# A change to a kernel

A Trainium2 kernel in raw Bass for eight cores. Each change is traced through the code before it is run; then its result is given, and at the end why.

## The inputs

From the reference program:

~~~python
D_MODEL = 1024
BATCH = 8
SEQ = 2048
DEPTH = 1
MIX_WIDTH = D_MODEL
CONV_WIDTH = MIX_WIDTH // 2
CONV_K = 3
RET_WIDTH = MIX_WIDTH - CONV_WIDTH
RET_HEADS = 4
RET_HEAD_DIM = RET_WIDTH // RET_HEADS
RET_CHUNK = 128
ROPE_BASE = 10000.0
N_IN_COLS = 3 * CONV_WIDTH + 4 * RET_WIDTH
D_FF = -(-8 * D_MODEL // (3 * 256)) * 256
DN_ALPHA = float((2 * DEPTH) ** 0.25)
DN_BETA = float((8 * DEPTH) ** -0.25)
LN_EPS = 1e-5
N_MOD = 6
def setup_inputs(seed: int = 0) -> dict:
    key = jax.random.key(seed)
    ks = jax.random.split(key, 16)
    d = D_MODEL
    f32 = jnp.float32
    x = jax.random.normal(ks[0], (BATCH, SEQ, d), f32)
    c = jax.random.normal(ks[1], (BATCH, d), f32)
    ada_w = jax.random.normal(ks[2], (DEPTH, d, N_MOD * d), f32) * d ** -0.5
    ada_b = jax.random.normal(ks[3], (DEPTH, N_MOD * d), f32) * 0.01
    w_in = jax.random.normal(ks[4], (DEPTH, d, N_IN_COLS), f32) * d ** -0.5
    v_lo = 3 * CONV_WIDTH + 2 * RET_WIDTH
    w_in = w_in.at[:, :, v_lo:v_lo + RET_WIDTH].multiply(DN_BETA)
    conv_w = jax.random.normal(ks[5], (DEPTH, CONV_K, CONV_WIDTH), f32) * CONV_K ** -0.5
    w_out = jax.random.normal(ks[6], (DEPTH, MIX_WIDTH, d), f32) * MIX_WIDTH ** -0.5 * DN_BETA
    ln1_g = 1.0 + 0.01 * jax.random.normal(ks[7], (DEPTH, d), f32)
    ln1_b = 0.01 * jax.random.normal(ks[8], (DEPTH, d), f32)
    w_gate = jax.random.normal(ks[9], (DEPTH, d, D_FF), f32) * d ** -0.5
    w_up = jax.random.normal(ks[10], (DEPTH, d, D_FF), f32) * d ** -0.5
    w_down = jax.random.normal(ks[11], (DEPTH, D_FF, d), f32) * D_FF ** -0.5 * DN_BETA
    ln2_g = 1.0 + 0.01 * jax.random.normal(ks[12], (DEPTH, d), f32)
    ln2_b = 0.01 * jax.random.normal(ks[13], (DEPTH, d), f32)
    return {"x": x, "c": c, "ada_w": ada_w, "ada_b": ada_b, "w_in": w_in,
            "conv_w": conv_w, "w_out": w_out, "ln1_g": ln1_g, "ln1_b": ln1_b,
            "w_gate": w_gate, "w_up": w_up, "w_down": w_down,
            "ln2_g": ln2_g, "ln2_b": ln2_b}
~~~

## The kernel

This version passes the check below. Parts that the changes do not touch are left out, as marked.

~~~python
import contextlib
import numpy as np
import ml_dtypes
import concourse.bass as bass
import concourse.mybir as mybir
from concourse.bass_utils import run_bass_kernel_spmd
F32 = mybir.dt.float32
BF16 = mybir.dt.bfloat16
U8 = mybir.dt.uint8
AF = mybir.ActivationFunctionType
ALU = mybir.AluOpType
D = 1024
# ... lines 13 to 18 left out
HD = 128
L = 128
# ... lines 21 to 26 stand in the diff
        self.off = 0
        self.nbytes = nbytes
    def alloc(self, shape_free, dtype, at=None):
# ... lines 30 to 35 left out
        if len(shape_free) > 1:
            names = " ".join("d%d" % i for i in range(len(shape_free)))
# ... lines 38 to 68 stand in the diff
    k = 0
    def gu(gi, fi, b, li=None):
        nonlocal k
        P.append(("gu", k, len(loads) - 1 if li is None else li, gi, fi, b))
        k += 1
    for fi in range(3):
        loads.append((0, fi))
        gu(0, fi, 0)
# ... lines 77 to 85 stand in the diff
        gu(0, fi, 1)
        P.append(("aff", fi))
        P.extend(extra[fi])
    for fi in range(8):
        loads.append((0, fi))
        gu(0, fi, 2)
        P.append(("fold", fi))
# ... lines 93 to 95 left out
    for fi in range(7):
# ... lines 97 to 102 left out
    for fi in range(7):
# ... lines 104 to 107 left out
    for fi in range(7):
# ... lines 109 to 112 left out
    for fi in range(7):
# ... lines 114 to 119 left out
def build(S):
    NT = S // 128
# ... lines 122 to 161 left out
    gL4, vdec, eps4 = dec[:, 0:4], dec[:, 4:8], dec[:, 8:12]
    convw = A.alloc([4, 3], F32)
    halo = A.alloc([4, 2], F32)
# ... lines 165 to 169 left out
    modT = A.alloc([32], F32)
# ... lines 171 to 174 left out
    l1 = ln_bufs()
# ... lines 176 to 180 left out
    Cs = A.alloc([512], F32, at=LN0 + 4096)
# ... lines 182 to 192 left out
    hT = [A.alloc([8, 512], BF16) for i in range(2)]
# ... lines 194 to 199 left out
    ubuf = A.alloc([514], F32)
# ... lines 201 to 210 left out
    U32 = A.alloc([4, 128], F32)
    U16 = A.alloc([4, 128], BF16)
# ... lines 213 to 221 left out
    wgu.append(A.alloc([2, 8, 128], BF16, at=K0 + 32768))
# ... lines 223 to 225 left out
    adal = [adab[0], A.alloc([8, 512], BF16, at=Y0 - 8192)]
# ... lines 227 to 231 left out
    sg_t = [A.alloc([512], F32, at=Y0 + 24576 + 2048 * i) for i in range(4)] + [sg[n % 2] for n in range(4, NT)]
    ps = [nc.alloc_psum_tensor("ps%d" % i, [128, 512], F32).ap() for i in range(8)]
# ... lines 234 to 244 left out
    with contextlib.ExitStack() as st:
        s = {k: st.enter_context(nc.semaphore(k)) for k in names}
        d_ada = [s["d_ada%d" % i] for i in range(4)]
        d_win = [s["d_win%d" % i] for i in range(7)]
        d_rope = [s["d_rope%d" % i] for i in range(2)]
        d_xt = [s["d_xt%d" % i] for i in range(2)]
        d_wgu = [s["d_wgu%d" % i] for i in range(NW + 3)]
        d_wd = [s["d_wd%d" % i] for i in range(2)]
# ... lines 253 to 259 stand in the diff
        P, LOADS = ffn_order()
        GU = [p[2:] for p in P if p[0] == "gu"]
        AUX = {p: i for i, p in enumerate(q for q in P if q[0] in ("out", "h2", "dn"))}
# ... lines 263 to 273 left out
        def _(e):
            def mod_columns(w, bk, col):
# ... lines 276 to 279 left out
                ins.then_inc(s["pe_ada"], 1)
# ... lines 281 to 284 left out
            def proj_conv(j, i, bk):
                tb, cc = divmod(i, 4)
# ... lines 287 to 290 left out
            def proj_tok(n, j0, done):
                tb, t = divmod(n, 4)
# ... lines 293 to 298 left out
            def proj_first(t, j, bk):
                for kc in range(8):
                    ins = e.matmul(ps[bk], lhsT=hT[0][:, kc, t * 128:(t + 1) * 128], rhs=win[:, 3 + j, kc, :],
                                   start=(kc == 0), stop=(kc == 7))
                return ins
# ... lines 304 to 308 left out
            for i, blk in enumerate(ADA_FIRST):
                e.wait_ge(d_ada[i], 16)
# ... lines 311 to 313 left out
            e.wait_ge(s["act_h"], 4)
            e.wait_ge(s["dve_h"], 4)
            e.wait_ge(d_win[0], 16)
            for cc in range(4):
                proj_conv(0, cc, cc).then_inc(s["pe_c1"], 1)
            e.wait_ge(d_win[1], 16)
            for cc in range(4):
                proj_conv(1, cc, 4 + cc).then_inc(s["pe_c2"], 1)
            e.wait_ge(d_win[2], 16)
            for cc in range(4):
                e.wait_ge(s["act_cs"], cc + 1)
                proj_conv(2, cc, cc).then_inc(s["pe_c3"], 1)
            e.wait_ge(d_win[3], 16)
            for t in range(4):
                e.wait_ge(s["dve_u"], t + 1)
                proj_first(t, 0, 4 + t).then_inc(s["pe_qk"], 1)
            e.wait_ge(d_win[4], 16)
# ... lines 331 to 355 stand in the diff
                    e.wait_ge(s["dve_u"], it[1] + 1)
                if it[0] == "c3":
                    e.wait_ge(s["dve_yc"], it[1] + 1)
                if it[0] == "ada":
# ... lines 360 to 362 left out
                if it[0] == "h2":
                    e.wait_ge(s["act_h2"], it[1] + 1)
            def out_half(m, half, bk):
                tb, t = divmod(m, 4)
# ... lines 367 to 370 left out
            def h2_group(g, bk):
                tb, dc = divmod(g, 8)
# ... lines 373 to 375 left out
            def fill(it):
                bk = ring(it)
                ring_free(POS[it])
                if it[0] == "x":
                    e.wait_ge(s["d_x"], 64 * (it[1] // 8 + 1))
                    x_group(it[1] % 8, bk)
                elif it[0] == "ada":
                    j, blk = it[1], ADA_LATER[it[1]]
                    e.wait_ge(d_ada[j % 2], 16 * (j // 2 + 2))
                    if blk in VEC_COL:
                        mod_columns(adal[j % 2], bk, 0)
                    else:
                        e.wait_ge(s["act_sc"], 2)
                        for kc in range(8):
# ... lines 390 to 396 stand in the diff
                elif it[0] == "c3":
                    proj_conv(2, it[1], bk).then_inc(s["pe_c3"], 1)
                elif it[0] == "out":
                    e.wait_ge(s["pl_wout"], 8)
                    e.wait_ge(s["dve_yc"], 4 * (it[1] // 4 + 1))
                    e.wait_ge(s["act_yT"], it[1] + 1)
                    out_half(it[1], it[2], bk)
                elif it[0] == "h2":
                    e.wait_ge(s["act_x1"], 4 * (it[1] // 8 + 1))
                    h2_group(it[1], bk)
            def transpose_qk(n):
# ... lines 408 to 414 stand in the diff
                    ins = e.transpose(psb[5][:, j * 128:(j + 1) * 128], qk_t[n][:, j * 128:(j + 1) * 128], identb)
                ins.then_inc(s["pe_trqk"], 1)
            def scores(n):
                e.wait_ge(s["act_qkT"], n + 1)
                for h in range(4):
                    ins = e.matmul(ps[5][:, h * 128:(h + 1) * 128], lhsT=qkT[:, 4 + h, :], rhs=qkT[:, h, :], start=True, stop=True)
                ins.then_inc(s["pe_S"], 1)
# ... lines 422 to 428 stand in the diff
                    ins = e.matmul(ps[6][:, h * 128:(h + 1) * 128], lhsT=qk_t[n][:, 512 + h * 128:512 + (h + 1) * 128],
                                   rhs=v_t[n][:, h * 128:(h + 1) * 128], start=True, stop=True)
                ins.then_inc(s["pe_T"], 1)
            def transpose_y(n):
                e.wait_ge(s["pl_yret"], n + 1)
                e.wait_ge(s["dve_pm"], min(n + 2, NT))
                if n == NT - 1:
                    e.wait_ge(s["act_yT"], NT - 1)
                for h in range(4):
                    ins = e.transpose(psb[5][:, h * 128:(h + 1) * 128], yret[:, h * 128:(h + 1) * 128], identb)
                ins.then_inc(s["pe_try"], 1)
            def retention(n):
                e.wait_ge(s["dve_pm"], n + 1)
                if n < NT - 1:
                    e.wait_ge(s["dve_u32a"], n + 1)
                else:
                    e.wait_ge(s["act_v"], NT)
                    e.wait_ge(s["act_rn"], 4 * n)
                if n > 0:
                    e.wait_ge(s["act_u16"], n)
                for h in range(4):
                    o = ps[6][:, h * 128:(h + 1) * 128]
                    ins = e.matmul(o, lhsT=Pm[:, h, :], rhs=v_t[n][:, h * 128:(h + 1) * 128], start=True, stop=(n == 0))
# ... lines 452 to 476 stand in the diff
                e.wait_ge(d_wgu[w], wcount(li))
                if gi == 0:
                    e.wait_ge(s["act_h2"], 8 * (b + 1))
                if k == 1:
                    e.wait_ge(s["act_sg"], NT)
# ... lines 482 to 501 left out
            def down(gi, n, pb):
                tb, t = divmod(n, 4)
                ng = FF_GROUPS[gi][1] - FF_GROUPS[gi][0]
                e.wait_ge(s["dve_a"], a_done[gi, tb])
                e.wait_ge(s["pl_wd"], FF_GROUPS[gi][1])
                for half in range(2):
                    for fi in range(ng):
                        ins = e.matmul(ps[pb + half], lhsT=aT[:, tb, fi, t * 128:(t + 1) * 128],
# ... lines 510 to 527 stand in the diff
                    pair_free(AUX[p])
                if p[0] == "gu":
                    gate_up(p[1])
                elif p[0] == "out":
# ... lines 532 to 534 left out
                elif p[0] == "h2":
# ... lines 536 to 541 left out
        def _(e):
            e.wait_ge(s["d_c"], 16)
            e.activation(out=sc_bf, in_=c_s, func=AF.Silu).then_inc(s["act_sc"], 1)
            e.activation(out=sc_bc, in_=c_s.unsqueeze(2).to_broadcast([128, 8, 128]), func=AF.Silu).then_inc(s["act_sc"], 1)
            def h_evac(g, bk):
                tb, dc = divmod(g, 8)
                e.wait_ge(s["pe_x"], g + 1)
                e.activation(out=hT[tb % 2][:, dc, :], in_=ps[bk], func=AF.Identity,
                             bias=modT[:, dc:dc + 1], scale=modT[:, 8 + dc:9 + dc]).then_inc(s["act_h"], 1)
            e.wait_ge(s["dve_mod"], 2)
            for dc in range(4):
                h_evac(dc, dc + 1)
            for cc in range(4):
                e.wait_ge(s["pe_c1"], cc + 1)
                e.activation(out=Cs4[cc], in_=ps[cc], func=AF.Copy).then_inc(s["act_cs"], 1)
            def v_evac(n, bk):
                for h in range(4):
                    hs = slice(h * 128, (h + 1) * 128)
# ... lines 560 to 573 stand in the diff
                e.activation(out=R[m], in_=R[m], func=AF.Identity, bias=B["nmr"][:, 0:1],
                             scale=B["rstd"][:, 0:1]).then_inc(s["act_x1"], 1)
            def h2_evac(g, bk):
                tb, dc = divmod(g, 8)
                e.wait_ge(s["pe_h2"], g + 1)
                e.activation(out=h2T[tb][:, dc, :], in_=ps[bk], func=AF.Identity,
                             bias=mod2[:, 8 + dc:9 + dc], scale=mod2[:, dc:dc + 1]).then_inc(s["act_h2"], 1)
            def fill(it):
                if it[0] == "x":
                    h_evac(it[1], ring(it))
                elif it[0] == "c1":
# ... lines 585 to 592 stand in the diff
                    h2_evac(it[1], ring(it))
            def qk_evac(n):
                e.wait_ge(s["pe_trqk"], n + 1)
                e.activation(out=qkT.rearrange("p a b -> p (a b)"), in_=psb[5], func=AF.Copy).then_inc(s["act_qkT"], 1)
            def norm_heads(n):
                e.wait_ge(s["dve_nmr"], n + 1)
                e.wait_ge(s["pl_yret"], n)
                for h in range(4):
                    e.activation(out=rn[:, h, :], in_=ps[6][:, h * 128:(h + 1) * 128], func=AF.Identity,
                                 bias=nmr[:, h:h + 1], scale=rstd[:, h:h + 1]).then_inc(s["act_rn"], 1)
            def y_evac(n):
                tb, t = divmod(n, 4)
# ... lines 605 to 649 stand in the diff
                e.wait_ge(s["pl_rstd2"], n + 1)
                e.activation(out=xn3[n % 4], in_=xn3[n % 4], func=AF.Copy, scale=l2[n % 2]["rstd"][:, 0:1]).then_inc(s["act_x2"], 1)
            for p in P[3:]:
                if p[0] == "gu":
                    silu(p[1])
                elif p[0] == "out":
                    x1_norm(p[1] - 1)
                elif p[0] == "norm":
# ... lines 658 to 664 left out
        def _(e):
            e.memset(U32, 0.0)
            e.memset(halo, 0.0).then_inc(s["dve_z"], 1)
# ... lines 668 to 687 left out
            def conv_u(i, bk, C, u):
                e.wait_ge(s["act_cs"], i + 1)
                e.wait_ge(s["pe_c2"], i + 1)
                e.tensor_tensor(out=u[:, 2:514], in0=ps[bk], in1=C, op=ALU.mult).then_inc(s["dve_u"], 1)
            def conv_taps(i, u, y):
                cc = i % 4
                e.wait_ge(s["dve_u"], i + 1)
                e.tensor_scalar(out=y, in0=u[:, 2:514], scalar1=convw[:, cc, 2:3], scalar2=None, op0=ALU.mult).then_inc(s["dve_yv"], 1)
# ... lines 696 to 702 left out
            def conv_out(i, bk, y):
                tb, cc = divmod(i, 4)
                e.wait_ge(s["pe_c3"], i + 1)
                e.wait_ge(s["dve_yv"], 3 * i + 3)
                e.tensor_tensor(out=yT[:, tb, cc, :], in0=ps[bk], in1=y, op=ALU.mult).then_inc(s["dve_yc"], 1)
# ... lines 708 to 714 left out
            def rotate(r, n, bk):
                tab = rope[(n // 4) % 2][:, n % 4, :]
                src = ps[bk].rearrange("p (h t f) -> p h t f", h=4, t=2)
                ctab = tab[:, 0:64].unsqueeze(1).unsqueeze(1).to_broadcast([128, 4, 2, 64])
                stab = tab[:, 64:192].rearrange("p (t f) -> p t f", t=2).unsqueeze(1).to_broadcast([128, 4, 2, 64])
                e.wait_ge(s["pe_qk"], r + 1)
                e.wait_ge(d_rope[(n // 4) % 2], 16 * (n // 8 + 1))
                if r >= 2:
                    e.wait_ge(s["pl_qk"], r - 1)
                e.tensor_tensor(out=rA[r % 2], in0=src, in1=ctab, op=ALU.mult)
                e.tensor_tensor(out=rB[r % 2], in0=src[:, :, ::-1, :], in1=stab, op=ALU.mult).then_inc(s["dve_rb"], 1)
            for t in range(4):
# ... lines 727 to 732 stand in the diff
                ins.then_inc(bn, 1)
                e.wait_ge(bn, n + 1)
                e.bn_aggr(out=B["mv"], in_=B["bn6"].rearrange("p a b -> p (a b)")).then_inc(mvs, 1)
            def shift_row(n, B, rstds, done):
                e.wait_ge(rstds, n + 1)
                e.scalar_tensor_tensor(out=B["nmr"], in0=B["mv"][:, 0:1], scalar=-1.0, in1=B["rstd"], op0=ALU.mult,
                                       op1=ALU.mult).then_inc(done, 1)
            def residual(m, half, bk):
# ... lines 741 to 744 left out
                e.scalar_tensor_tensor(out=R[m][:, hs], in0=xt[m % 2][:, hs], scalar=ALPHA, in1=ps[bk],
                                       op0=ALU.mult, op1=ALU.add).then_inc(s["dve_res"], 1)
# ... lines 747 to 754 stand in the diff
                    e.wait_ge(s["pe_ada"], 4 + j + 1)
                    if blk in VEC_COL:
                        mod_add(blk, ps[ring(it)][:, 0:4], s["dve_ada"])
                    else:
# ... lines 759 to 762 left out
                        e.tensor_tensor(out=G[:, hs], in0=ps[ring(it)], in1=G[:, hs], op=ALU.add).then_inc(s["dve_ada"], 1)
                    if j == 5:
                        e.wait_ge(s["dve_ada"], 6)
                        e.wait_ge(s["d_lnT"], 32)
                        e.tensor_tensor(out=mod2[:, 0:8], in0=lnT[:, 0:8], in1=modT[:, 24:32], op=ALU.mult)
                        e.tensor_tensor(out=mod2[:, 8:16], in0=lnT[:, 8:16], in1=modT[:, 24:32], op=ALU.mult).then_inc(s["dve_m2"], 1)
                        e.wait_ge(s["dve_m2"], 1)
# ... lines 770 to 778 stand in the diff
                    conv_out(it[1], ring(it), yv)
                elif it[0] == "out":
                    residual(it[1], it[2], ring(it))
                    if it[2] == 1:
                        row_stats1(it[1])
            def shift_heads(n):
                e.wait_ge(s["pl_rstd"], n + 1)
                e.scalar_tensor_tensor(out=nmr, in0=mv[:, :, 0], scalar=-1.0, in1=rstd, op0=ALU.mult,
                                       op1=ALU.mult).then_inc(s["dve_nmr"], 1)
            def mask(n):
                e.wait_ge(s["pe_S"], n + 1)
                e.tensor_tensor(out=Pm, in0=ps[5].rearrange("p (h i) -> p h i", h=4),
                                in1=maskT.unsqueeze(1).to_broadcast([128, 4, 128]), op=ALU.mult).then_inc(s["dve_pm"], 1)
            def head_stats(n):
                e.wait_ge(s["pe_r"], n + 1)
                for h in range(4):
                    ins = e.bn_stats(out=bn6[:, h, :], in_=ps[6][:, h * 128:(h + 1) * 128])
                ins.then_inc(s["dve_bn"], 1)
                e.wait_ge(s["dve_bn"], n + 1)
# ... lines 798 to 835 stand in the diff
                    e.wait_ge(s["d_ln"], 32)
                e.wait_ge(s["pe_h2"], 8 * (n // 4 + 1))
                e.tensor_tensor(out=R[n], in0=R[n], in1=lng, op=ALU.mult).then_inc(s["dve_lng"], 1)
                e.wait_ge(s["dve_lng"], n + 1)
                e.tensor_tensor(out=R[n], in0=R[n], in1=lnb, op=ALU.add).then_inc(s["dve_lnb"], 1)
            def down_add(gi, n, pb):
                for half in range(2):
                    hs = slice(half * 512, (half + 1) * 512)
                    e.wait_ge(s["pe_dn"], 2 * NT * gi + 2 * n + half + 1)
                    if gi == 0:
                        e.wait_ge(s["dve_lnb"], n + 1)
                        e.scalar_tensor_tensor(out=R[n][:, hs], in0=R[n][:, hs], scalar=ALPHA, in1=ps[pb + half],
                                               op0=ALU.mult, op1=ALU.add).then_inc(s["dve_dn"], 1)
                    else:
                        e.wait_ge(s["dve_dn"], 2 * NT * (gi - 1) + 2 * n + half + 1)
                        e.tensor_tensor(out=R[n][:, hs], in0=ps[pb + half], in1=R[n][:, hs], op=ALU.add).then_inc(s["dve_dn"], 1)
            def center_x2(n):
# ... lines 853 to 858 left out
                e.scalar_tensor_tensor(out=xn3[n % 4], in0=R[n], scalar=l2[n % 2]["mv"][:, 0:1], in1=lng, op0=ALU.subtract,
                                       op1=ALU.mult).then_inc(s["dve_lng2"], 1)
            for p in P[3:]:
                if p[0] == "gu":
                    glu(p[1])
                elif p[0] == "out":
# ... lines 865 to 870 stand in the diff
                    affine_x1(p[1])
                elif p[0] == "dn":
# ... lines 873 to 882 left out
            for half in range(2):
                xh = xn3[(NT - 1) % 4][:, half * 512:(half + 1) * 512]
                e.scalar_tensor_tensor(out=xh, in0=xh, scalar=l2[(NT - 1) % 2]["rstd"][:, 0:1], in1=lnb[:, half * 512:(half + 1) * 512],
                                       op0=ALU.mult, op1=ALU.add).then_inc(s["dve_last"], 1)
        @block.gpsimd
        def _(e):
            def ada_load(w, sem, blk):
                e.dma_start(out=w, in_=adaw_v[:, :, blk * 512:(blk + 1) * 512]).then_inc(sem, 16)
# ... lines 891 to 900 left out
            def qk_add(r, n, c0):
                e.wait_ge(s["dve_rb"], r + 1)
                e.tensor_tensor(out=qk_t[n][:, c0:c0 + 512], in0=rA[r % 2].rearrange("p a b c -> p (a b c)"),
                                in1=rB[r % 2].rearrange("p a b c -> p (a b c)"), op=ALU.add).then_inc(s["pl_qk"], 1)
# ... lines 905 to 908 left out
            def rstd_row(n, B, mvs, ves, rstds, normed):
# ... lines 910 to 912 left out
                e.tensor_scalar(out=B["ve"], in0=B["mv"][:, 1:2], scalar1=LN_EPS, scalar2=None, op0=ALU.add).then_inc(ves, 1)
                e.wait_ge(ves, n + 1)
                e.tensor_tensor(out=B["rstd"], in0=B["ve"], in1=mhalf[:, 0:1], op=ALU.pow).then_inc(rstds, 1)
            def wgu_load(i):
# ... lines 917 to 923 left out
                if w >= NW:
# ... lines 925 to 952 stand in the diff
                    e.wait_ge(s["dve_ada"], 2)
# ... lines 954 to 969 stand in the diff
                    e.wait_ge(s["pe_out"], 2 * NT)
# ... lines 971 to 974 left out
                e.tensor_tensor(out=wd_s[:, fc - FF_GROUPS[gi][0], :], in0=wst3[fc % 2], in1=G_f, op=ALU.mult).then_inc(s["pl_wd"], 1)
            def affine_x2(n):
                e.wait_ge(s["act_x2"], n + 1)
                e.tensor_tensor(out=xn3[n % 4], in0=xn3[n % 4], in1=lnb, op=ALU.add).then_inc(s["pl_lnb2"], 1)
# ... lines 979 to 994 left out
        def _(e):
            def x_load(tb):
                for t in range(4):
                    n = tb * 4 + t
                    e.dma_start(out=xblk[:, t, :], in_=x_d[n * 128:(n + 1) * 128, :]).then_inc(s["d_x"], 16)
# ... lines 1000 to 1005 left out
            x_load(0)
# ... lines 1007 to 1009 left out
            e.dma_start(out=convw.rearrange("p a b -> p (a b)"), in_=convw_d).then_inc(s["d_mask"], 16)
# ... lines 1011 to 1017 stand in the diff
            e.dma_start(out=G_f, in_=adabg_d[1:2, :].partition_broadcast(128)[:, 0, :]).then_inc(s["d_gates"], 16)
            e.dma_start(out=lnT[:, 0:8], in_=ln1gT_d).then_inc(s["d_lnT"], 16)
            e.dma_start(out=lnT[:, 8:16], in_=ln1bT_d).then_inc(s["d_lnT"], 16)
            e.wait_ge(s["pe_x"], 16)
            x_load(2)
# ... lines 1023 to 1035 stand in the diff
                if n == 11:
                    e.wait_ge(s["pe_vg"], 24)
                    xt_load(0)
                    xt_load(1)
                if n == 13:
                    e.wait_ge(s["pl_wout"], 8)
                    e.wait_ge(s["dve_yc"], NT)
# ... lines 1043 to 1069 left out
def _constants(S):
    NT = S // 128
# ... lines 1072 to 1091 left out
def make_in_maps(S, x, c, ada_w, ada_b, w_in, conv_w, w_out, ln1_g, ln1_b, w_gate, w_up, w_down, ln2_g, ln2_b):
    B = x.shape[0]
# ... lines 1094 to 1111 left out
def kernel(x, c, ada_w, ada_b, w_in, conv_w, w_out, ln1_g, ln1_b, w_gate, w_up, w_down, ln2_g, ln2_b):
    x = np.asarray(x)
    B, S, _ = x.shape
# ... lines 1115 to 1120 left out
~~~

## The check

Each version is built for the chip and then run in the instruction-level simulator with its race detector on. The run must end, and the outputs must be finite and agree with the reference within bounds. A version can fail by a data race, a semaphore race, a deadlock, NaN or inf, wrong values, a read of memory that it has not written, or a refusal by the build. The simulator fills memory that was never written with NaN and refuses most reads of bytes that still belong to an earlier tile. The race detector takes semaphore waits and drains, with what follows from them, as order. Queue order serves between TensorE's matmuls and transposes, except in the row-tile case below; on another engine it does not order a compute instruction's write after an earlier compute instruction's read, whatever the distance. It also counts as data races, when nothing orders them, two engines on one PSUM bank and 32-partition quadrant, reads included; two matmuls from different row tiles of one tiling mode into one bank and quadrant; and two Pool instructions in which different Q7 cores both read or both write the same 16 partitions, the cores being counted from each operand's start partition. A wait on an engine's compute instruction covers its earlier compute instructions. Most reads of SBUF or PSUM bytes last written under another tensor's name are refused, padding included.

## Change 1, to the kernel above

~~~diff
--- before.py
+++ after.py
@@ -21,6 +21,7 @@
 VEC_COL = {0: 0, 1: 4, 2: 8, 3: 12, 6: 16, 7: 20, 8: 24, 9: 28}
 ADA_FIRST = [2, 3, 0, 1]
 ADA_LATER = [4, 5, 6, 7, 8, 9, 10, 11]
+NIT = 18
 class Arena:
     def __init__(self, nc, nbytes):
         self.t = nc.alloc_sbuf_tensor("arena", [128, nbytes], U8).ap()
@@ -38,31 +39,40 @@
             ap = ap.rearrange("p (%s) -> p %s" % (names, names), **{"d%d" % i: int(v) for i, v in enumerate(shape_free)})
         return ap
 def fillers():
-    F = {n: [] for n in range(18)}
-    def x(n, tb, lo, hi):
-        F[n] += [("x", 8 * tb + dc) for dc in range(lo, hi)]
-    def conv(n, tb, cc):
-        F[n] += [("c1", 4 * tb + cc), ("c2", 4 * tb + cc), ("c3", 4 * tb + cc)]
-    def out(n, m):
-        F[n] += [("out", m, 0), ("out", m, 1)]
-    for n in range(1, 12):
-        if n in (2, 3, 4, 5):
-            x(n, 2, (0, 2, 5, 6)[n - 2], (2, 5, 6, 8)[n - 2])
-        if n in (8, 9):
-            x(n, 3, 4 * (n - 8), 4 * (n - 7))
-        first, last = (n + 3, n + 4) if n < 10 else (13, 15) if n == 10 else (15, 16)
-        for i in range(first, last):
-            conv(n, i // 4, i % 4)
-        if n <= 8:
-            F[n].insert(len(F[n]) - 1, ("ada", n - 1))
-    for n in range(12, 16):
-        out(n, 2 * (n - 12))
-        out(n, 2 * (n - 12) + 1)
-    o = F[15]
-    F[15] = [o[0], ("h2", 0), ("h2", 1), o[1], ("h2", 2), ("h2", 3), o[2], ("h2", 4), ("h2", 5), o[3], ("h2", 6), ("h2", 7)]
-    out(16, 8)
-    out(17, 9)
-    F[17] += [("h2", g) for g in range(8, 16)]
+    F = {n: [[], [], [], []] for n in range(NIT)}
+    def x(tb, lo, hi):
+        return [("x", 8 * tb + dc) for dc in range(lo, hi)]
+    def conv(i):
+        return [("c1", i), ("c2", i), ("c3", i)]
+    def ada(j):
+        return [("ada", j)]
+    def out(m):
+        return [("out", m, 0), ("out", m, 1)]
+    def h2(tb, lo, hi):
+        return [("h2", 8 * tb + dc) for dc in range(lo, hi)]
+    F[0][0] = conv(4)
+    c = conv(5)
+    F[1] = [[], [], [c[0]], [c[1]] + ada(0) + [c[2]]]
+    for n in (2, 3):
+        c = conv(4 + n)
+        F[n] = [[c[0]], x(2, 4 * n - 8, 4 * n - 6), [c[1]] + x(2, 4 * n - 6, 4 * n - 4), ada(n - 1) + [c[2]]]
+    for n in (4, 5, 6, 7):
+        c = conv(4 + n)
+        F[n] = [[c[0]], [], [c[1]] + ada(n - 1), [c[2]]]
+    F[8] = [x(3, 0, 2), x(3, 2, 4), x(3, 4, 6) + ada(7), x(3, 6, 8)]
+    for n, i in ((9, 12), (11, 15)):
+        c = conv(i)
+        F[n] = [[c[0]], [], [c[1]], [c[2]]]
+    c, d = conv(13), conv(14)
+    F[10] = [[c[0]], [c[1]], [c[2], d[0]], [d[1], d[2]]]
+    for n in (12, 13, 14):
+        a, b = out(2 * n - 24), out(2 * n - 23)
+        F[n] = [[a[0]], [a[1]], [b[0]], [b[1]]]
+    a, b = out(6), out(7)
+    F[15] = [h2(0, 0, 2), h2(0, 2, 3), [a[0]] + h2(0, 3, 4) + [a[1]], h2(0, 4, 5) + [b[0]] + h2(0, 5, 6) + [b[1]]]
+    a, b = out(8), out(9)
+    F[16] = [[a[0]], [a[1]] + h2(0, 6, 8), [b[0], b[1]] + h2(1, 0, 2), h2(1, 2, 4)]
+    F[17] = [h2(1, 4, 5), h2(1, 5, 8), out(10), []]
     return F
 def ffn_order():
     P, loads = [], []
@@ -77,9 +87,9 @@
     for fi in range(3):
         gu(0, fi, 1, fi)
         P.append(("aff", fi))
-        P.append(("out", 10 + fi))
-    extra = {3: [("out", 13)], 4: [("out", 14), ("h2", 2, 0), ("h2", 2, 1)], 5: [("out", 15), ("h2", 2, 2), ("h2", 2, 3)],
-             6: [("norm", 15)], 7: [("h2", 3, 0), ("h2", 3, 1), ("h2", 3, 2), ("h2", 3, 3)]}
+        P.append(("out", 11 + fi))
+    extra = {3: [("out", 14), ("h2", 2, 0)], 4: [("out", 15), ("h2", 2, 1)], 5: [("h2", 2, 2), ("h2", 2, 3), ("norm", 15)],
+             6: [("h2", 3, 0), ("h2", 3, 1)], 7: [("h2", 3, 2), ("h2", 3, 3)]}
     for fi in range(3, 8):
         loads.append((0, fi))
         gu(0, fi, 0)
@@ -253,7 +263,7 @@
         d_out = [s["d_out%d" % i] for i in range(4)]
         block = st.enter_context(nc.Block())
         FILL = fillers()
-        ITEMS = [it for n in range(NT + 2) for it in FILL[n]]
+        ITEMS = [it for n in range(NIT) for place in FILL[n] for it in place]
         POS = {it: i for i, it in enumerate(ITEMS)}
         def ring(it):
             return (4, 7)[POS[it] % 2]
@@ -331,25 +341,14 @@
             for t in range(4):
                 e.wait_ge(s["dve_yc"], t + 1)
                 proj_first(t, 1, t).then_inc(s["pe_qk"], 1)
-            e.wait_ge(d_win[5], 16)
-            for t in range(4):
-                e.wait_ge(s["dve_rb"], t + 1)
-                proj_first(t, 2, 4 + t).then_inc(s["pe_vg"], 1)
-            e.wait_ge(d_win[6], 16)
-            for t in range(4):
-                e.wait_ge(s["dve_rb"], 4 + t + 1)
-                proj_first(t, 3, t).then_inc(s["pe_vg"], 1)
             e.wait_ge(s["d_x"], 128)
             for dc in range(8):
-                if dc < 4:
-                    e.wait_ge(s["act_v"], dc + 1)
-                else:
-                    e.wait_ge(s["act_sg"], dc - 3)
+                e.wait_ge(s["dve_rb"], dc + 1)
                 x_group(dc, (dc + 4) % 8)
             def ring_free(i):
                 it = ITEMS[i - 2] if i >= 2 else ("none",)
                 if it[0] == "x":
-                    e.wait_ge(s["act_h"], it[1] - 3)
+                    e.wait_ge(s["act_h"], it[1] - 7)
                 if it[0] == "c1":
                     e.wait_ge(s["act_cs"], it[1] + 1)
                 if it[0] == "c2":
@@ -390,7 +389,9 @@
                             ins = e.matmul(ps[bk], lhsT=sc_bc[:, kc, :], rhs=adal[j % 2][:, kc, :], start=(kc == 0), stop=(kc == 7))
                         ins.then_inc(s["pe_ada"], 1)
                 elif it[0] == "c1":
-                    e.wait_ge(s["act_h"], 8 * (it[1] // 4) + 4)
+                    e.wait_ge(s["act_h"], 8 * (it[1] // 4))
+                    if it[1] == 4:
+                        e.wait_ge(s["dve_h"], 8)
                     proj_conv(0, it[1], bk).then_inc(s["pe_c1"], 1)
                 elif it[0] == "c2":
                     proj_conv(1, it[1], bk).then_inc(s["pe_c2"], 1)
@@ -408,7 +409,7 @@
                 e.wait_ge(s["pl_qk"], 2 * n + 2 if n >= 4 else n + 5)
                 if n == 0:
                     e.wait_ge(s["d_idb"], 16)
-                    e.wait_ge(s["act_h"], 6)
+                    e.wait_ge(s["act_v"], 1)
                 if n >= 2:
                     e.wait_ge(s["act_yT"], n - 1)
                 for j in range(8):
@@ -422,7 +423,7 @@
             def state(n):
                 e.wait_ge(s["act_v"], n + 1)
                 if n == 0:
-                    e.wait_ge(s["act_h"], 7)
+                    e.wait_ge(s["act_v"], 2)
                 else:
                     e.wait_ge(s["act_rn"], 4 * n)
                 for h in range(4):
@@ -452,25 +453,51 @@
                     if n > 0:
                         ins = e.matmul(o, lhsT=qkT[:, h, :], rhs=U16[:, h, :], start=False, stop=True)
                 ins.then_inc(s["pe_r"], 1)
+            def first_gate(lo, hi):
+                e.wait_ge(d_win[6], 16)
+                for t in range(lo, hi):
+                    e.wait_ge(s["dve_h"], 4 + t + 1)
+                    proj_first(t, 3, t).then_inc(s["pe_vg"], 1)
+            for it in FILL[0][0]:
+                fill(it)
+            e.wait_ge(d_win[5], 16)
+            for t in range(4):
+                if t == 2:
+                    e.wait_ge(s["dve_u"], 5)
+                if t == 3:
+                    e.wait_ge(s["dve_yc"], 5)
+                proj_first(t, 2, (5, 6, 7, 4)[t]).then_inc(s["pe_vg"], 1)
             for n in range(1, NT):
+                before_S, before_qk, before_vg, after = FILL[n]
                 transpose_qk(n - 1)
-                if n < 4:
-                    for it in FILL[n][:-2]:
-                        fill(it)
-                else:
-                    e.wait_ge(s["act_h"], 8 * (n // 4) + 4)
+                if n == 1:
+                    first_gate(0, 2)
+                for it in before_S:
+                    fill(it)
+                scores(n - 1)
+                state(n - 1)
+                if n == 1:
+                    first_gate(2, 4)
+                for it in before_qk:
+                    fill(it)
+                if n >= 4:
+                    e.wait_ge(s["act_h"], 8 * (n // 4))
                     e.wait_ge(s["dve_rb"], 2 * n)
+                    if n == 4:
+                        e.wait_ge(s["act_sg"], 4)
                     proj_tok(n, 0, s["pe_qk"])
-                scores(n - 1)
+                if n >= 2:
+                    transpose_y(n - 2)
+                retention(n - 1)
+                if n == 1:
+                    e.wait_ge(s["act_v"], 4)
+                for it in before_vg:
+                    fill(it)
                 if n >= 4:
                     e.wait_ge(s["act_sg"], n)
                     proj_tok(n, 2, s["pe_vg"])
-                state(n - 1)
-                if n >= 2:
-                    transpose_y(n - 2)
-                for it in FILL[n][-2:] if n < 4 else FILL[n]:
+                for it in after:
                     fill(it)
-                retention(n - 1)
             def gate_up(k):
                 li, gi, fi, b = GU[k]
                 w, pb = wslot(li), 2 * (k % 2)
@@ -510,18 +537,24 @@
                                        rhs=wd_s[:, fi, half * 512:(half + 1) * 512], start=(fi == 0), stop=(fi == ng - 1))
                     ins.then_inc(s["pe_dn"], 1)
             transpose_qk(NT - 1)
+            for it in FILL[16][0]:
+                fill(it)
+            scores(NT - 1)
+            for it in FILL[16][1]:
+                fill(it)
+            transpose_y(NT - 2)
+            retention(NT - 1)
             gate_up(0)
-            scores(NT - 1)
+            for it in FILL[16][2]:
+                fill(it)
             gate_up(1)
-            transpose_y(NT - 2)
-            for it in FILL[16]:
-                fill(it)
-            retention(NT - 1)
+            for it in FILL[16][3]:
+                fill(it)
+            transpose_y(NT - 1)
+            for it in FILL[17][0]:
+                fill(it)
             gate_up(2)
-            for it in FILL[17][:-4]:
-                fill(it)
-            transpose_y(NT - 1)
-            for it in FILL[17][-4:]:
+            for it in FILL[17][1] + FILL[17][2]:
                 fill(it)
             for p in P[3:]:
                 if p in AUX:
@@ -560,14 +593,8 @@
                     ins = e.activation(out=v_t[n][:, hs], in_=ps[bk][:, hs], func=AF.Copy, scale=vdec[:, h:h + 1])
                 ins.then_inc(s["act_v"], 1)
             e.wait_ge(s["d_mask"], 48)
-            for t in range(4):
-                e.wait_ge(s["pe_vg"], t + 1)
-                v_evac(t, 4 + t)
-            for t in range(4):
-                e.wait_ge(s["pe_vg"], 4 + t + 1)
-                e.activation(out=sg_t[t], in_=ps[t], func=AF.Silu).then_inc(s["act_sg"], 1)
-            for dc in range(8):
-                h_evac(8 + dc, (dc + 4) % 8)
+            for dc in range(4):
+                h_evac(8 + dc, dc + 4)
             def x1_norm(m):
                 B = l1[m % 2]
                 e.wait_ge(s["dve_nmr1"], m + 1)
@@ -585,8 +612,6 @@
                     e.wait_ge(s["pe_c1"], it[1] + 1)
                     e.wait_ge(s["dve_u"], it[1])
                     e.activation(out=Cs, in_=ps[ring(it)], func=AF.Copy).then_inc(s["act_cs"], 1)
-                elif it[0] == "out" and it[2] == 1 and it[1] > 0:
-                    x1_norm(it[1] - 1)
                 elif it[0] == "h2":
                     if it[1] == 0:
                         e.wait_ge(s["dve_m2"], 2)
@@ -605,45 +630,66 @@
                 e.wait_ge(s["pe_try"], n + 1)
                 e.activation(out=yT[:, tb, 4:8, t * 128:(t + 1) * 128],
                              in_=psb[5][:, 0:512].rearrange("p (h i) -> p h i", h=4), func=AF.Copy).then_inc(s["act_yT"], 1)
+            for it in FILL[0][0]:
+                fill(it)
+            for t in range(4):
+                e.wait_ge(s["pe_vg"], t + 1)
+                v_evac(t, (5, 6, 7, 4)[t])
             for n in range(1, NT):
+                before_S, before_qk, before_vg, after = FILL[n]
                 qk_evac(n - 1)
+                if n == 1:
+                    for t in range(4):
+                        e.wait_ge(s["pe_vg"], 4 + t + 1)
+                        e.activation(out=sg_t[t], in_=ps[t], func=AF.Silu).then_inc(s["act_sg"], 1)
+                for it in before_S + before_qk:
+                    fill(it)
                 if n >= 2:
-                    norm_heads(n - 2)
-                if n < 4:
-                    for it in FILL[n][:-2]:
-                        fill(it)
-                else:
+                    y_evac(n - 2)
+                e.wait_ge(s["pl_u32"], n)
+                e.wait_ge(s["pe_r"], n)
+                e.activation(out=U16, in_=U32, func=AF.Copy).then_inc(s["act_u16"], 1)
+                if n >= 13:
+                    x1_norm(2 * n - 25)
+                for it in before_vg:
+                    fill(it)
+                norm_heads(n - 1)
+                if n >= 4:
                     e.wait_ge(s["pe_vg"], 2 * n + 1)
                     v_evac(n, 2)
                     e.wait_ge(s["pe_vg"], 2 * n + 2)
                     if n >= 6:
                         e.wait_ge(s["pl_yret"], n - 1)
                     e.activation(out=sg_t[n], in_=ps[3], func=AF.Silu).then_inc(s["act_sg"], 1)
-                if n >= 2:
-                    y_evac(n - 2)
-                for it in FILL[n][-2:] if n < 4 else FILL[n]:
+                for it in after:
                     fill(it)
-                e.wait_ge(s["pl_u32"], n)
-                e.wait_ge(s["pe_r"], n)
-                e.activation(out=U16, in_=U32, func=AF.Copy).then_inc(s["act_u16"], 1)
+                if 12 <= n < 15:
+                    x1_norm(2 * n - 24)
             def silu(k):
                 e.wait_ge(s["pe_gu"], 2 * k + 1)
                 if k >= 4:
                     e.wait_ge(s["dve_a"], k - 3)
                 e.activation(out=sgate[k % 4], in_=ps[2 * (k % 2)], func=AF.Silu).then_inc(s["act_si"], 1)
             qk_evac(NT - 1)
-            norm_heads(NT - 2)
+            x1_norm(6)
+            for it in FILL[16][0] + FILL[16][1]:
+                fill(it)
+            y_evac(NT - 2)
+            x1_norm(7)
             silu(0)
+            norm_heads(NT - 1)
+            for it in FILL[16][2]:
+                fill(it)
+            x1_norm(8)
             silu(1)
-            y_evac(NT - 2)
-            for it in FILL[16]:
-                fill(it)
+            for it in FILL[16][3]:
+                fill(it)
+            y_evac(NT - 1)
+            for it in FILL[17][0]:
+                fill(it)
+            x1_norm(9)
             silu(2)
-            norm_heads(NT - 1)
-            for it in FILL[17][:-4]:
-                fill(it)
-            y_evac(NT - 1)
-            for it in FILL[17][-4:]:
+            for it in FILL[17][1] + FILL[17][2]:
                 fill(it)
             def x2_norm(n):
                 e.wait_ge(s["dve_lng2"], n + 1)
@@ -727,6 +773,10 @@
                 rotate(t, t, 4 + t)
             for t in range(4):
                 rotate(4 + t, t, t)
+            for dc in range(4, 8):
+                e.wait_ge(s["pe_x"], 8 + dc + 1)
+                e.tensor_scalar(out=hT[1][:, dc, :], in0=ps[dc - 4], scalar1=modT[:, 8 + dc:9 + dc],
+                                scalar2=modT[:, dc:dc + 1], op0=ALU.mult, op1=ALU.add).then_inc(s["dve_h"], 1)
             def stats(src, B, bn, mvs, n):
                 for half in range(2):
                     ins = e.bn_stats(out=B["bn6"][:, half, :], in_=src[:, half * 512:(half + 1) * 512])
@@ -747,8 +797,15 @@
             def row_stats1(m):
                 e.wait_ge(s["dve_res"], 2 * m + 2)
                 stats(R[m], l1[m % 2], s["dve_bn1"], s["dve_mv1"], m)
-                if m > 0:
-                    shift_row(m - 1, l1[(m - 1) % 2], s["pl_rstd1"], s["dve_nmr1"])
+            def shift_row1(m):
+                shift_row(m, l1[m % 2], s["pl_rstd1"], s["dve_nmr1"])
+            def gated(places):
+                for it in places:
+                    if it[0] == "c2":
+                        i = it[1]
+                        e.wait_ge(s["dve_yv"], 3 * i)
+                        e.tensor_copy(out=ubuf[:, 0:2], in_=halo[:, i % 4, :])
+                        conv_u(i, ring(it), Cs, ubuf)
             def fill(it):
                 if it[0] == "ada":
                     j, blk = it[1], ADA_LATER[it[1]]
@@ -770,9 +827,6 @@
                         e.tensor_tensor(out=mod2[:, 8:16], in0=mod2[:, 8:16], in1=modT[:, 16:24], op=ALU.add).then_inc(s["dve_m2"], 1)
                 elif it[0] == "c2":
                     i = it[1]
-                    e.wait_ge(s["dve_yv"], 3 * i)
-                    e.tensor_copy(out=ubuf[:, 0:2], in_=halo[:, i % 4, :])
-                    conv_u(i, ring(it), Cs, ubuf)
                     e.wait_ge(s["dve_yc"], i)
                     conv_taps(i, ubuf, yv)
                 elif it[0] == "c3":
@@ -798,38 +852,61 @@
                 for h in range(4):
                     ins = e.bn_aggr(out=mv[:, h, :], in_=bn6[:, h, :])
                 ins.then_inc(s["dve_mv"], 1)
+            for it in FILL[0][0]:
+                gated([it])
+                fill(it)
             for n in range(1, NT):
-                if n >= 2:
-                    shift_heads(n - 2)
-                if n < 4:
-                    for it in FILL[n][:-2]:
-                        fill(it)
-                else:
-                    rotate(2 * n, n, 0)
-                    rotate(2 * n + 1, n, 1)
+                before_S, before_qk, before_vg, after = FILL[n]
+                for it in before_S:
+                    fill(it)
                 mask(n - 1)
                 e.wait_ge(s["pe_T"], n)
                 if n > 1:
                     e.wait_ge(s["act_u16"], n - 1)
                 e.tensor_tensor(out=U32, in0=ps[6].rearrange("p (h i) -> p h i", h=4), in1=U32, op=ALU.add).then_inc(s["dve_u32a"], 1)
-                for it in FILL[n][-2:] if n < 4 else FILL[n]:
+                if n >= 13:
+                    shift_row1(2 * n - 25)
+                for it in before_qk:
+                    gated([it])
                     fill(it)
                 head_stats(n - 1)
+                if n >= 4:
+                    rotate(2 * n, n, 0)
+                if n < 4:
+                    gated(before_vg)
+                shift_heads(n - 1)
+                if n >= 4:
+                    gated(before_vg)
+                    rotate(2 * n + 1, n, 1)
+                if 12 <= n < 15:
+                    shift_row1(2 * n - 24)
+                for it in before_vg:
+                    fill(it)
+                for it in after:
+                    gated([it])
+                    fill(it)
             def glu(k):
                 li, gi, fi, b = GU[k]
                 e.wait_ge(s["pe_gu"], 2 * k + 2)
                 e.wait_ge(s["act_si"], k + 1)
                 e.tensor_tensor(out=aT[:, b, fi, :], in0=ps[2 * (k % 2) + 1], in1=sgate[k % 4], op=ALU.mult).then_inc(s["dve_a"], 1)
-            shift_heads(NT - 2)
+            shift_row1(6)
+            for it in FILL[16][0]:
+                fill(it)
+            mask(NT - 1)
+            shift_row1(7)
+            for it in FILL[16][1]:
+                fill(it)
+            head_stats(NT - 1)
             glu(0)
-            mask(NT - 1)
+            shift_heads(NT - 1)
+            for it in FILL[16][2]:
+                fill(it)
+            shift_row1(8)
             glu(1)
-            for it in FILL[16]:
-                fill(it)
-            head_stats(NT - 1)
+            shift_row1(9)
             glu(2)
-            shift_heads(NT - 1)
-            for it in FILL[17]:
+            for it in FILL[17][2]:
                 fill(it)
             def affine_x1(n):
                 if n == 0:
@@ -865,6 +942,7 @@
                     residual(p[1], 0, pair(p))
                     residual(p[1], 1, pair(p) + 1)
                     row_stats1(p[1])
+                    shift_row1(p[1] - 1)
                 elif p[0] == "norm":
                     shift_row(p[1], l1[p[1] % 2], s["pl_rstd1"], s["dve_nmr1"])
                 elif p[0] == "aff":
@@ -925,28 +1003,19 @@
                     e.wait_ge(s["pe_gu"], 2 * a_done[2, 1])
                 e.dma_start(out=wgu[w][:, 0, :, :], in_=wg_v[:, :, fc * 128:(fc + 1) * 128]).then_inc(d_wgu[w], 16)
                 e.dma_start(out=wgu[w][:, 1, :, :], in_=wu_v[:, :, fc * 128:(fc + 1) * 128]).then_inc(d_wgu[w], 16)
-            def gate_heads(n):
+            def head_rstd(n):
                 e.wait_ge(s["dve_mv"], n + 1)
                 e.tensor_tensor(out=ve, in0=mv[:, :, 1], in1=eps4, op=ALU.add).then_inc(s["pl_ve"], 1)
                 e.wait_ge(s["pl_ve"], n + 1)
                 e.wait_ge(s["act_rn"], 4 * n)
                 e.tensor_tensor(out=rstd, in0=ve, in1=mhalf, op=ALU.pow).then_inc(s["pl_rstd"], 1)
+            def gate_mul(n):
                 e.wait_ge(s["act_rn"], 4 * n + 4)
                 e.wait_ge(s["pe_try"], n)
                 e.tensor_tensor(out=yret, in0=rn.rearrange("p a b -> p (a b)"), in1=sg_t[n], op=ALU.mult).then_inc(s["pl_yret"], 1)
             def out_rstd(m):
                 rstd_row(m, l1[m % 2], s["dve_mv1"], s["pl_ve1"], s["pl_rstd1"], s["act_x1"])
             for n in range(1, NT):
-                if n >= 2:
-                    gate_heads(n - 2)
-                if n >= 4:
-                    qk_add(2 * n, n, 0)
-                    qk_add(2 * n + 1, n, 512)
-                e.wait_ge(s["dve_u32a"], n)
-                e.tensor_tensor(out=U32, in0=U32, in1=gL4.unsqueeze(2).to_broadcast([128, 4, 128]), op=ALU.mult).then_inc(s["pl_u32"], 1)
-                if n < 7:
-                    e.wait_ge(s["pe_ada"], 4 + n)
-                    ada_load(adal[(n + 1) % 2], d_ada[(n + 1) % 2], ADA_LATER[n + 1])
                 if 4 <= n < 12:
                     kc = n - 4
                     e.wait_ge(s["d_wst"], 16 * (kc + 1))
@@ -954,16 +1023,31 @@
                     if kc == 4:
                         e.wait_ge(s["pe_ada"], 12)
                     e.tensor_tensor(out=wout[:, kc, :], in0=wstage, in1=G_m, op=ALU.mult).then_inc(s["pl_wout"], 1)
+                e.wait_ge(s["dve_u32a"], n)
+                e.tensor_tensor(out=U32, in0=U32, in1=gL4.unsqueeze(2).to_broadcast([128, 4, 128]), op=ALU.mult).then_inc(s["pl_u32"], 1)
+                if 12 <= n < 15:
+                    out_rstd(2 * (n - 12))
+                head_rstd(n - 1)
+                if n >= 4:
+                    qk_add(2 * n, n, 0)
+                gate_mul(n - 1)
+                if n >= 4:
+                    qk_add(2 * n + 1, n, 512)
+                if n < 7:
+                    e.wait_ge(s["pe_ada"], 4 + n)
+                    ada_load(adal[(n + 1) % 2], d_ada[(n + 1) % 2], ADA_LATER[n + 1])
                 if n == 13:
                     for i in range(NW - 1):
                         wgu_load(i)
+                if n == 15:
+                    out_rstd(6)
                 if n >= 12:
-                    out_rstd(2 * (n - 12))
                     out_rstd(2 * (n - 12) + 1)
-            gate_heads(NT - 2)
             out_rstd(8)
-            gate_heads(NT - 1)
+            head_rstd(NT - 1)
+            gate_mul(NT - 1)
             out_rstd(9)
+            out_rstd(10)
             def fold_down(fc):
                 e.wait_ge(d_wd[fc % 2], 16 * (fc // 2 + 1))
                 if fc == 0:
@@ -1011,7 +1095,7 @@
             e.dma_start(out=identb, in_=identb_d).then_inc(s["d_idb"], 16)
             e.dma_start(out=rope[0].rearrange("p a b -> p (a b)"), in_=rope_d[0]).then_inc(d_rope[0], 16)
             e.wait_ge(s["pe_x"], 8)
-            e.wait_ge(d_win[4], 16)
+            e.wait_ge(d_win[2], 16)
             x_load(1)
             e.dma_start(out=rope[1].rearrange("p a b -> p (a b)"), in_=rope_d[1]).then_inc(d_rope[1], 16)
             e.dma_start(out=G_m, in_=adabg_d[0:1, :].partition_broadcast(128)[:, 0, :]).then_inc(s["d_gates"], 16)
@@ -1023,13 +1107,13 @@
             e.wait_ge(s["dve_rb"], 8)
             e.dma_start(out=rope[0].rearrange("p a b -> p (a b)"), in_=rope_d[2]).then_inc(d_rope[0], 16)
             for n in range(3, NT):
+                if n == 4:
+                    e.wait_ge(s["pe_x"], 24)
+                    x_load(3)
                 if 3 <= n < 11:
                     kc = n - 3
                     e.wait_ge(s["pl_wout"], kc)
                     e.dma_start(out=wstage, in_=wout_d[kc * 128:(kc + 1) * 128, :]).then_inc(s["d_wst"], 16)
-                if n == 5:
-                    e.wait_ge(s["pe_x"], 24)
-                    x_load(3)
                 if n == 8:
                     e.wait_ge(s["dve_rb"], 16)
                     e.dma_start(out=rope[1].rearrange("p a b -> p (a b)"), in_=rope_d[3]).then_inc(d_rope[1], 16)
~~~

### Trace

1. The hunks, in the diff's order.
 - `fillers()` becomes four places per n, `NIT = 18`; `ffn_order` moves "out" 11 to 15 and the h2 groups of blocks 2 and 3.
 - PE: the first v and gate projections move behind `FILL[0]` and into n = 1 with banks (5, 6, 7, 4) and 0 to 3; block 1's x groups wait on `dve_rb`; `ring_free` uses `it[1] - 7`; `c1` waits `act_h` 8*tb; `transpose_qk(0)` and `state(0)` wait on `act_v`; the n loop and tail are reordered.
 - ACT: four block-1 evacuations go; `U16`, `norm_heads`, `x1_norm` move.
 - DVE: four hT[1] evacuations come in (`dve_h` 5 to 8); `gated`, `shift_row1`, `rotate` are re-placed.
 - Pool: `gate_heads` splits into `head_rstd` and `gate_mul`. SP: `x_load(1)` waits on `d_win[2]`, `x_load(3)` moves to n == 4.

2. Count of `act_h`. Block 0 gives 4 from ACT and 4 on `dve_h`; block 1 now gives 4 from ACT (total 8) and `dve_h` 8. Block 2's group 16+dc makes `act_h` 9+dc, so group g gives g-7. `ring_free` waits `it[1] - 7`: exact. `c1` of block 2 waits 16, block 3 waits 24, block 1 waits 8 and `dve_h` 8. For n = 4, `8*(n//4)` is 8, and `dve_h` 8 was met at c1(4). These close.

3. Block 1 x groups on PE: group dc goes to bank (dc+4)%8 after `dve_rb` dc+1. Rotate r = 0..3 reads banks 4 to 7, r = 4..7 banks 0 to 3. dc = 0 takes bank 4 after rotate 0; dc = 4 takes bank 0 after rotate 4. ACT reads dc+4 for dc 0 to 3; DVE reads `ps[dc - 4]` for dc 4 to 7. The banks agree. hT[1] had no earlier reader to protect.

4. Does block 1's `pe_x` wait, 8+dc+1, hold? `h_evac(8+dc)` waits g+1 = 9+dc; the DVE loop waits 8+dc+1. Equal. DVE operands are PSUM in, bf16 SBUF out, two pointer scalars of F32: legal.

5. `FILL[0]`: c1(4), c2(4), c3(4) at positions 0, 1, 2, banks 4, 7, 4. `ring_free(0)` waits for nothing; bank 4 was read by ACT's dc = 0, covered by `act_h` 8. c2(4) into bank 7, also `act_h` 8. c3(4) into bank 4 after `act_cs` 5. The v projections take 5, 6 (ACT's dc 1, 2, covered), then bank 7 after `dve_u` 5 and bank 4 after `dve_yc` 5. ACT's `v_evac` uses the same list. Next ring item, c1(5) at position 3, bank 7, looks back at position 1, c2(4); bank 7 now also holds v of t = 2.

6. Is bank 7 clear before the next fill? At n = 1 before_S is empty and before_qk holds c1(5), bank 7. Before it PE ran `transpose_qk(0)` with `act_v` 1, then `state(0)` with `act_v` 1 then 2. `v_evac(2)` of bank 7 raises `act_v` to 3. In n = 1: `F[1] = [[], [], [c[0]], [c[1]] + ada(0) + [c[2]]]`; so before_S = [], before_qk = [], before_vg = [c1(5)], after = the rest. PE waits `act_v` 4 immediately before before_vg. Bank 7 and bank 4 are both drained. This corrects the placement just given and closes.

7. Bank 5 and 6 at n = 1. `transpose_qk(0)` writes bank 5 after `act_v` 1, whose evacuation read bank 5. `state(0)` writes bank 6 after `act_v` 2. `first_gate(0,2)` writes banks 0, 1 after `dve_h` 5, 6, i.e. after DVE read `ps[0]`, `ps[1]`; banks 2, 3 after `dve_h` 7, 8. Then proj_tok(4, 0) writes banks 0 and 1 after `act_sg` 4. Closed.

8. Order on ACT at n = 1: c1(4) copy, v_evac 0..3, `qk_evac(0)`, gate Silu 0..3, `U16`, then c1(5), `norm_heads(0)`, after. PE reaches `scores(0)` on `act_qkT` 1, then `state(0)`, then `first_gate(2, 4)`, then `retention(0)`. ACT's Silu needs `pe_vg` 8, issued before retention: no cycle. `U16` waits `pl_u32` 1 and `pe_r` 1; `pe_r` 1 needs `dve_u32a` 1 and `dve_pm` 1. DVE order: c2(4), taps, c3(4), mask(0), U32 add, `head_stats(0)` on `pe_r` 1, `gated([c1(5)])` nothing, `shift_heads(0)`, then after. PE then: `act_v` 4, c1(5), c2(5) after `ring_free`, ada(0), c3(5). `F[1]` proceeds.

9. Does `U16` conversion race with the next U32 add? Add waits `act_u16` n-1; the Pool multiply waits `dve_u32a` n. The add at n reads U32 written by Pool at n-1, and ACT waited `pl_u32`, so it follows. `retention(n)` waits `act_u16` n. Closed.

10. Bank 6: `state(n)` waits `act_rn` 4n, heads n-1 read. `retention(n)` overwrites state after `dve_u32a` n+1; `norm_heads(n)` reads after `dve_nmr`, itself after `pe_r`. DVE's `head_stats` precedes `shift_heads`, and ACT's read follows through `dve_nmr`. Pool's `head_rstd(n)` waits `act_rn` 4n before overwriting rstd; `shift_heads(n)` overwrites nmr after `pl_rstd` n+1, which followed that wait. `mv`/`bn6` overwritten at n+1: `head_stats(n+1)` waits `pe_r` n+2, whose `state(n+1)` waited `act_rn` 4n+4, after nmr, after Pool. Closed.

11. Bank 5: `transpose_qk(n)` waits `act_yT` n-1 for n ≥ 2 (yT of n-2); `transpose_y(n-2)` is now issued after `scores(n-1)`, and waits `dve_pm` min(n, NT), i.e. mask(n-1), before overwriting the scores. `transpose_qk(n)` at the next n then waits `act_yT` n-1. `qk_evac` overwriting qkT: `pe_trqk` n+1 is later in PE order than retention(n-1), the reader. For n = 1, `transpose_qk(1)` follows mask(0) through `retention(0)`'s `dve_pm` 1. At the end `transpose_y(14)` waits `dve_pm` 16, and `transpose_y(15)` waits `act_yT` 15. Closed.

12. Deadlock test at a middle trip, n = 5. PE: transpose_qk(4) needs `pl_qk` 10: Pool's qk_add(9) in trip 4 follows gate_mul(3), needing `act_rn` 16 from `norm_heads(3)`, trip 4, and `pe_try` 3, from transpose_y(2), PE trip 4. All earlier. Then c1(9), scores(4), state(4), c2(9), ada(4), proj_tok qk on `dve_rb` 10 (rotates 8, 9 of trip 4), transpose_y(3) on `pl_yret` 4, retention(4), c3 after v/g. DVE trip 5: mask(4), U32, gated c2(9), taps, ada(4), head_stats(4), rotate(10), shift_heads, rotate(11), then after's c3. ACT: c1(9), y_evac(3), U16, norm_heads(4), v, gate. Rotate 10 needs `pl_qk` 9, i.e. qk_add(8) done. Pool: rstd, qk_add(10), gate_mul, qk_add(11). `shift_heads` sits before rotate(11); no cycle at this trip.

13. Trip 10 on DVE: before_S c1(13); before_qk c2(13); before_vg c3(13), c1(14); after c2(14), c3(14). PE's c1(14) waits ring two back: c2(13), `dve_u` 14. ACT's c1(14) copy over Cs waits `dve_u` 14. u(14) waits `dve_yv` 42, taps(13) done. Yv rewritten by taps(14) waits `dve_yc` 14, c3(13), earlier on DVE. In trip 11 c1(15) waits as usual. Trips 2, 3: x items lie in before_qk and before_vg; hT[0] block 2 overwrites block 0's after its readers: `first_gate` and v reads lie earlier on PE, and `h_evac`'s `pe_x` wait covers them. For block 3, hT[1] is last read by proj_tok(7, 2), before trip 8's x(3). Closed.

14. x_load: `pe_x` 24 comes in trip 3, so `x_load(3)` at n == 4 precedes wstage kc = 1, which waits `pl_wout` 1 from Pool trip 4. x(3) groups wait `d_x` 256. Pool's wout at trip 4 waits `dve_ada` 2 (ada 1, trip 2). Is `x_load(1)`'s earlier gate, `d_win[2]`, a buffer guard? `pe_x` 8 still covers xblk; the rope[1] target's earlier use is not printed.

15. Tail `out`/x1 order. Pool: trips 12 to 14 `out_rstd` 0 to 5, trip 15 runs 6 and 7, then 8, 9, 10. DVE trip 13 before_qk place: `shift_row1(1)`, trip 13 later 2, trip 14 3, 4, trip 15 5, tail 6, 7, 8, 9; P's out 11 shifts 10. Sequence unbroken. ACT: x1_norm 0 (n = 12), 1, 2, 3, 4, 5, then 6 to 9 and out 11's x1_norm(10). Agrees. `row_stats1(m)` reuses l1[m%2] of m-2: at m = 2, DVE trip 13 has run shift_row1(0) in trip 12; `rstd_row` carries a wait on `act_x1`. In the tail, out(10) sits in `FILL[17][2]` after shift_row1(9), with 8 done. nmr of m overwritten needs x1_norm(m-2) done: `out_rstd` waits the passed `act_x1`, and `shift_row1` follows its `pl_rstd1`.

16. h2(0, 0..7) needs `act_x1` 4: x1_norm(3) is ACT trip 14's start... x1_norm(2*14-25 = 3) in trip 14. h2(1) items, trip 16, need `act_x1` 8: x1_norm(7) is issued before silu(0), ahead of [16][2]. PE [16][1] holds out(8) half 1 and h2 6, 7 before scores' successor; no `act_x1` 8 there. h2(0) evacuation waits `dve_m2` 2 from ada 5, trip 6. `gate_up(0)` waits `act_h2` 8: h2 6, 7 evacuated in [16][1], earlier. `gate_up(1)` waits `act_sg` 16: trip 15. gate_up(2) bank pair 0 is reused after glu(0).

17. Out items need `act_yT`: out(8) waits 9, `dve_yc` 12. out(6) in trip 15 needs 7 and `dve_yc` 8. xt[m%2] reload lies in unseen lines; its wait presumably counts `dve_res`, which still rises in the same order. `P` h2 entries: block 2 needs x1 8 to 11, where x1_norm(11) runs with out 12, before h2 2 in extra[3]; block 3 needs x1_norm(15), "norm" in extra[5], before extra[6]. `aff` fi 0..2 and their waits on `pe_h2` sit after block 0's groups.

18. Nothing found fails. The riskiest new access is PE's c1(5) into bank 7 under ACT's `v_evac(2)`; `if n == 1: e.wait_ge(s["act_v"], 4)` closes it. Next is the reuse of bank 5 between mask and `transpose_y`, held by `dve_pm`. The forecast is a pass, with left-out waits (xt reload, rope[1], `ring_free` tail) as the doubt.

Verdict before the run: it passes the check (chance of passing: 71 in 100).

### Result

The version deadlocked.

~~~text
DeadlockException: Deadlock detected!
simulate(): machine quiescent with 5 timeline(s) still parked — deadlock:
  Core 0: PL waits for PE, PE waits for ACT, ACT waits for PL.
  Core 0: PL is stuck at I-7786 (EventSemaphore, just before kernel.py:1025): pe_ada (Sem138) is 11 and must be >= 12. PE I-1446 (Matmult, kernel.py:389) would add 1, but comes 10 instructions after I-1436, where PE is stuck.
  Core 0: PE is stuck at I-1436 (EventSemaphore, just before kernel.py:389): act_h (Sem155) is 20 and must be >= 21. ACT I-5368 (Activation, kernel.py:582) would add 1, but comes 4 instructions after I-5364, where ACT is stuck; 3 more instructions would add to it.
  Core 0: ACT is stuck at I-5364 (EventSemaphore, just before kernel.py:651): pl_u32 (Sem198) is 7 and must be >= 8. PL I-7789 (TensorTensor, kernel.py:1027) would add 1, but comes 3 instructions after I-7786, where PL is stuck; 7 more instructions would add to it.
  Core 0: DVE is stuck at I-6410 (EventSemaphore, just before kernel.py:840): pl_rstd (Sem195) is 7 and must be >= 8. PL I-7794 (TensorTensor, kernel.py:1011) would add 1, but comes 8 instructions after I-7786, where PL is stuck; 8 more instructions would add to it.
  Core 0: SP is stuck at I-8306 (EventSemaphore, just before kernel.py:1116): pl_wout (Sem199) is 4 and must be >= 5. PL I-7787 (TensorTensor, kernel.py:1025) would add 1, but comes 1 instruction after I-7786, where PL is stuck; 3 more instructions would add to it.
~~~

## Trying a fix

The message closes a ring in trip n = 8. Pool, at `kc == 4`, waits `pe_ada` 12, that is `ada(7)`. PE's `ada(7)` is in `F[8]`'s third place, two items behind `("x", 28)`, so `ring_free` waits `act_h` 28-7 = 21. ACT evacuates x 28 only in `before_vg`, after the `U16` copy, which waits `pl_u32` 8. Pool's U32 multiply, which gives that count, now stands below the `wout` block, where Pool is stuck. The changed Pool order sets it off; formerly the multiply came first. DVE (`pl_rstd` 8) and SP (`pl_wout` 5) only follow. A repair must give `pl_u32` 8 before waiting for `ada(7)`. Restoring that order is enough, and leaves the filler ring and all its counts alone.

~~~diff
--- before.py
+++ after.py
@@ -1017,4 +1017,6 @@
                 rstd_row(m, l1[m % 2], s["dve_mv1"], s["pl_ve1"], s["pl_rstd1"], s["act_x1"])
             for n in range(1, NT):
+                e.wait_ge(s["dve_u32a"], n)
+                e.tensor_tensor(out=U32, in0=U32, in1=gL4.unsqueeze(2).to_broadcast([128, 4, 128]), op=ALU.mult).then_inc(s["pl_u32"], 1)
                 if 4 <= n < 12:
                     kc = n - 4
@@ -1024,6 +1026,4 @@
                         e.wait_ge(s["pe_ada"], 12)
                     e.tensor_tensor(out=wout[:, kc, :], in0=wstage, in1=G_m, op=ALU.mult).then_inc(s["pl_wout"], 1)
-                e.wait_ge(s["dve_u32a"], n)
-                e.tensor_tensor(out=U32, in0=U32, in1=gL4.unsqueeze(2).to_broadcast([128, 4, 128]), op=ALU.mult).then_inc(s["pl_u32"], 1)
                 if 12 <= n < 15:
                     out_rstd(2 * (n - 12))
~~~

Pool's multiply needs only `dve_u32a` 8, which DVE gives before `head_stats(7)`. ACT then passes `U16` and evacuates x 28, and PE issues `ada(7)` before Pool has to run `head_rstd(7)`; nothing up to there needs Pool's later work. No count or buffer changes. The risk is a fault hidden behind trip 8: the ring and `x1_norm` order of the tail were recounted and close, but aliased buffers in left-out lines were not visible. Chance of passing: 77 in 100.

The patched version passed the check.

The run confirms that giving `pl_u32` before the wait for `ada(7)` ends the deadlock and that it hid no second fault the check sees; the patched version was not run on a chip. The patch cures the fault. It gives up one part of the change, the `wout` multiply ahead of the U32 multiply. The try's sentence "A repair must give `pl_u32` 8 before waiting for `ada(7)`" is too strict: the ring can also be cut where `ada(7)` comes to depend on ACT's work below `U16`. `ada(7)` at the head of the first place of `F[8]` would look back at `ada(6)` instead of `x` 28, so by the printed code it is another candidate, untested.

## Why change 1 failed

The deciding rule comes from the code and the message: each engine's stream stops at an unmet wait, so an increment below a wait cannot help to meet it. Before the change two orders protected these lines: Pool multiplied U32 before the `wout` block, and ACT ran the trip's fillers before `U16`. The waits are real, so a chip would hang too; the Trainium skill's "Debugging Trainium Hangs" page lists unsatisfiable semaphore waits as a cause (not run).

The trace in hindsight. Step 12 went wrong. It ran the deadlock test at n = 5 only and gave Pool's trip as "rstd, qk_add(10), gate_mul, qk_add(11)", leaving out the `wout` block and the U32 multiply. At n = 5, kc is 1, so the extra wait is absent. It also misplaced trip 5's third-place fillers: `F[5]` holds c2(9) and ada(4) in `before_vg`, which PE runs after `retention(4)`, not before the q/k `proj_tok`, and which DVE reaches after `shift_heads(4)`, not before `head_stats(4)`.

Step 14 checked kc = 0 against `dve_ada` 2 and never evaluated `if kc == 4: e.wait_ge(s["pe_ada"], 12)`. Step 1 did not list the block's move. Step 13 followed the x(3) items of trip 8 for their buffer, not ACT's new order around them.

Step 2's count, group g gives g-7, holds and was the piece needed to run n = 8. Step 17's "presumably counts" for the xt reload was a guess, not a check.

To carry over. When a change puts a wait ahead of an increment on one engine, by moving either, take each trip in which the wait stands, those with a conditional wait included (here `kc == 4`, n = 8), and ask whether the awaited instruction needs that later increment through any other engine, in the order that each engine's stream has after the change.
